# A change to a kernel

A Trainium2 kernel in Tile. Each change is traced through the code before it is run; then its result is given, and at the end why.

## The reference

~~~python
import numpy as np
def setup_inputs():
    batch, heads, seq, dim = (8, 12, 1024, 64)
    return {'Q': np.random.randn(batch, heads, seq, dim).astype(np.float32), 'K': np.random.randn(batch, heads, seq, dim).astype(np.float32), 'V': np.random.randn(batch, heads, seq, dim).astype(np.float32), 'stride': 64}
def reference(Q: np.ndarray, K: np.ndarray, V: np.ndarray, stride: int) -> np.ndarray:
    batch, heads, seq, dim = Q.shape
    scale = 1.0 / np.sqrt(dim)
    result = np.zeros_like(V)
    for i in range(seq):
        attend_positions = np.arange(0, seq, stride)
        q = Q[:, :, i:i + 1, :].copy()
        k = K[:, :, attend_positions, :].copy()
        v = V[:, :, attend_positions, :].copy()
        scores = np.einsum('bhqd,bhkd->bhqk', q, k) * scale
        weights = np.exp(scores - np.max(scores, axis=-1, keepdims=True))
        weights = weights / (np.sum(weights, axis=-1, keepdims=True) + 1e-10)
        result[:, :, i, :] = np.einsum('bhqk,bhkd->bhqd', weights, v)[:, :, 0, :]
    return result.astype(np.float32)
import numpy as _np_drawn
_drawn = setup_inputs
def setup_inputs():
    _np_drawn.random.seed(228257001)
    return _drawn()
~~~

## The kernel

This version passes the check below.

~~~python
import dataclasses
import math
from contextlib import ExitStack
import concourse.bass as bass
import concourse.tile as tile
from concourse import bass_utils, mybir
from concourse.masks import make_identity
from concourse._compat import with_exitstack
FP32 = mybir.dt.float32
BF16 = mybir.dt.bfloat16
I16 = mybir.dt.int16
I32 = mybir.dt.int32
AF = mybir.ActivationFunctionType
ALU = mybir.AluOpType
def _ap_with(ap: bass.AP, new_ap, extra_offset: int = 0) -> bass.AP:
    return dataclasses.replace(
        ap, ap=[list(p) for p in new_ap], offset=ap.offset + extra_offset
    )
def _copy(nc, out: bass.AP, in_: bass.AP):
    sides = [
        mybir.BassSymbolicTensorAccessPattern(
            ap=side.ap, dtype=side.dtype, bass_ap=side,
            is_dma=True, for_custom_bir_dma=True,
        )
        for side in (in_, out)
    ]
    return nc.sync.add_instruction(
        mybir.InstDMACopy(
            name=nc.get_next_instruction_name(), engine=mybir.EngineType.SP,
            ins=sides[:1], outs=sides[1:], queue="qSPDynamicHW",
            mode="Copy",
        )
    )
@with_exitstack
def kernel_body(
    ctx: ExitStack,
    tc: tile.TileContext,
    Q: bass.AP,
    K: bass.AP,
    V: bass.AP,
    stride: int,
    out: bass.AP,
):
    nc = tc.nc
    B, H, S, D = Q.shape
    NK = S // stride
    scale = 1.0 / math.sqrt(D)
    P = 128
    HG = 4
    NG = B * H // HG
    NC = NG // 2
    SD = S * D
    KW = P + NK
    assert B * H == NG * HG and S == 1024 and D == 64 and NK == 16
    QBUFS = 10
    OBUFS = 8
    const = ctx.enter_context(tc.tile_pool(name="const", bufs=1))
    qn_pool = ctx.enter_context(tc.tile_pool(name="qn", bufs=QBUFS))
    out_pool = ctx.enter_context(tc.tile_pool(name="outsb", bufs=OBUFS))
    qb_pool = ctx.enter_context(tc.tile_pool(name="qb", bufs=2))
    qt_pool = ctx.enter_context(tc.tile_pool(name="qt", bufs=2))
    rec_pool = ctx.enter_context(tc.tile_pool(name="rec", bufs=2))
    psum_sc = ctx.enter_context(tc.tile_pool(name="psc", bufs=2, space=bass.MemoryType.PSUM))
    psum_o = ctx.enter_context(tc.tile_pool(name="po", bufs=2, space=bass.MemoryType.PSUM))
    ctx.enter_context(tc.manual_schedule())
    k_raw = const.tile([P, NC, D], FP32, name="k_raw")
    v_raw = const.tile([P, NC, D], FP32, name="v_raw")
    kv_src = [[stride * D, P], [2 * HG * SD, NC], [1, D]]
    qn = {}
    def load(g):
        qn[g] = qn_pool.tile([P, 32 * D], FP32, name="qn", tag="qn")
        n = P if g < 2 else 32
        _copy(nc, qn[g], _ap_with(Q, [[HG * SD // n, n], [1, HG * SD // n]], g * HG * SD))
    nc.sync.dma_start(k_raw, _ap_with(K, kv_src))
    load(0)
    nc.sync.dma_start(v_raw, _ap_with(V, kv_src))
    for g in range(1, QBUFS):
        load(g)
    identity = const.tile([P, P], BF16, name="identity")
    make_identity(nc, identity)
    id_v = identity.rearrange("p (c b a k) -> p c b a k", c=2, b=2, a=2)
    perm_v = const.tile([P, 2, 2, 2, 2, NK], BF16, name="perm_v")
    iota_p = const.tile([P, 1], I16, name="iota_p")
    nc.gpsimd.iota(iota_p, pattern=[[0, 1]], base=0, channel_multiplier=1)
    col4 = const.tile([P, 4], I16, name="col4")
    nc.gpsimd.iota(col4, pattern=[[1, 4]], base=0, channel_multiplier=0)
    for c in range(2):
        for a in range(2):
            for e in range(2):
                nc.gpsimd.tensor_copy(
                    out=perm_v[:, c, a, :, e], in_=id_v[:, c, :, a]
                )
    k_t = const.tile([P, NG, 2, KW], BF16, name="k_t")
    nc.vector.memset(k_t[:, 0:8], 0.0)
    w_bufs = []
    for i in range(3):
        w = const.tile([P, 8, P], BF16, name=f"w{i}")
        nc.vector.memset(w, 0.0)
        w_bufs.append(w)
    nc.gpsimd.memset(k_t[:, 8:NG], 0.0)
    slot_i = const.tile([P, 1], I16, name="slot_i")
    nc.vector.tensor_scalar(
        out=slot_i, in0=iota_p, scalar1=4, scalar2=3,
        op0=ALU.logical_shift_right, op1=ALU.bitwise_and,
    )
    slot_f = const.tile([P, 1], FP32, name="slot_f")
    nc.vector.tensor_copy(out=slot_f, in_=slot_i)
    s_sel = const.tile([P, 4], BF16, name="s_sel")
    nc.vector.tensor_scalar(
        out=s_sel, in0=col4, scalar1=slot_f, scalar2=None, op0=ALU.is_equal
    )
    v_bufs = []
    for i in range(3):
        v = const.tile([P, 4 * D + 4], BF16, name=f"v{i}")
        nc.vector.tensor_copy(out=v[:, 4 * D :], in_=s_sel)
        v_bufs.append(v)
    mask = const.tile([P, 4, D], BF16, name="mask")
    nc.vector.tensor_copy(out=mask, in_=s_sel.unsqueeze(2).to_broadcast([P, 4, D]))
    k_bf = const.tile([P, NC, D], BF16, name="k_bf")
    k_r = const.tile([P, NC, D], BF16, name="k_r")
    v_bf = const.tile([P, NC, D], BF16, name="v_bf")
    v_rep = const.tile([P, NC, 2, D], BF16, name="v_rep")
    def key_rows(m):
        part = slice(4 * m, 4 * m + 4)
        nc.scalar.copy(k_bf[:, part], k_raw[:, part])
        nc.vector.transpose(
            k_r[:, part].rearrange("p n d -> p (n d)").bitcast(I32),
            k_bf[:, part].rearrange("p n d -> p (n d)").bitcast(I32),
        )
    def keys(m, c):
        for s in range(4):
            src, dst, col = 32 * (2 * c + s % 2), 32 * (2 * (s % 2) + s // 2), NK + 32 * s
            op = nc.vector.tensor_copy if m == 0 and s >= 2 else nc.scalar.copy
            op(
                k_t[dst : dst + 32, 8 * m + c : 8 * m + 8 : 2, :, col : col + NK],
                k_r[src : src + 32, 4 * m : 4 * m + 4].rearrange(
                    "p n (a k f) -> p a n f k", a=2, f=2
                )[:, s // 2],
            )
    def value_rows(n):
        for c in range(2):
            vp = psum_sc.tile([P, NC // 2, D], FP32, name="vp", tag="sc")
            nc.tensor.matmul(
                vp, lhsT=perm_v[:, c].rearrange("p a b e k -> p (a b e k)"),
                rhs=v_bf[:, 6 * n : 6 * n + 6], start=True, stop=True,
            )
            nc.vector.tensor_copy(out=v_rep[:, 6 * n : 6 * n + 6, c], in_=vp)
    qb, qt, wt, vb, rec, out_sb = {}, {}, {}, {}, {}, {}
    def values(g):
        vb[g] = v_bufs[g % 3]
        nc.gpsimd.tensor_tensor(
            out=vb[g][:, 0 : 4 * D].rearrange("p (s d) -> p s d", s=4), in0=mask,
            in1=v_rep[:, g // 2, g % 2].unsqueeze(1).to_broadcast([P, 4, D]),
            op=ALU.mult,
        )
    def cast(g):
        qb[g] = qb_pool.tile([P, 32 * D], BF16, name="qb", tag="qb")
        half = 16 * D
        nc.gpsimd.tensor_copy(out=qb[g][:, 0:half], in_=qn[g][:, 0:half])
        nc.scalar.copy(qb[g][:, half:], qn[g][:, half:])
    def transpose(g):
        qt[g] = qt_pool.tile([P, 32 * D], BF16, name="qt", tag="qt")
        nc.vector.transpose(qt[g].bitcast(I32), qb[g].bitcast(I32))
    def scores(g):
        sc = psum_sc.tile([P, 512], FP32, name="sc", tag="sc")
        q = qt[g]
        for e in range(2):
            for f in range(2):
                nc.tensor.matmul(
                    sc, lhsT=k_t[:, g, f, NK * (1 - e) : NK * (1 - e) + P],
                    rhs=_ap_with(
                        q, [q.ap[0], [D, 8], [16 * D, 2], [2, 32]],
                        extra_offset=8 * D * e + f,
                    ),
                    start=e + f == 0, stop=e + f == 2,
                )
        w = wt[g] = w_bufs[g % 3]
        for a in range(2):
            wa = w[64 * a : 64 * a + 64]
            nc.scalar.activation(
                out=_ap_with(wa, [wa.ap[0], [P, 8], [1, 2], [2, 32]], extra_offset=64 * a),
                in_=sc[64 * a : 64 * a + 64].rearrange("p (t x q) -> p t x q", t=8, x=2),
                func=AF.Exp, bias=0.0, scale=scale,
            )
    def outputs(g, c):
        if c == 0:
            out_sb[g] = out_pool.tile([P, 4, 8, D], FP32, name="out_sb", tag="out_sb")
            rec[g] = rec_pool.tile([P, 8, 4], FP32, name="rec", tag="rec")
        i0, n = ((0, 3), (3, 2), (5, 3))[c]
        ps = psum_o.tile([P, 3, 512], FP32, name="o_ps", tag="o")
        for i in range(n):
            nc.tensor.matmul(
                ps[:, i, 0 : 4 * D + 4], lhsT=wt[g][:, i0 + i], rhs=vb[g],
                start=True, stop=True,
            )
        r = rec[g][:, i0 : i0 + n]
        o = ps[:, 0:n, 0 : 4 * D].rearrange("p i (s d) -> p i s d", s=4)
        to = out_sb[g][:, :, i0 : i0 + n].rearrange("p s i d -> p i s d")
        by = r.unsqueeze(3).to_broadcast([P, n, 4, D])
        nc.vector.reciprocal(r, ps[:, 0:n, 4 * D : 4 * D + 4])
        if c < 2:
            nc.vector.tensor_tensor(out=to, in0=o, in1=by, op=ALU.mult)
        else:
            nc.scalar.copy(to, o)
            nc.gpsimd.tensor_tensor(out=to, in0=to, in1=by, op=ALU.mult)
    def store(g):
        o = out_sb[g]
        _copy(
            nc,
            _ap_with(out, [[16 * D, P], [2 * SD, 2], [1, 16 * D]], g * HG * SD),
            _ap_with(o, [o.ap[0], [1, 1], [1, 32 * D]]),
        )
    key_rows(0)
    keys(0, 0)
    cast(0)
    transpose(0)
    keys(0, 1)
    scores(0)
    cast(1)
    nc.vector.tensor_copy(out=v_bf, in_=v_raw)
    value_rows(0)
    values(0)
    values(1)
    transpose(1)
    cast(2)
    def ahead(g):
        if g + 2 < NG:
            transpose(g + 2)
        if g + 1 < NG:
            scores(g + 1)
        if g + 2 < NG:
            values(g + 2)
        if g + 3 < NG:
            cast(g + 3)
    for g in range(NG):
        if g > 0:
            ahead(g)
        for c in range(3):
            outputs(g, c)
        if g == 0:
            ahead(g)
        if g in (1, 5):
            key_rows(g // 4 + 1)
        if g in (2, 3, 6, 7):
            keys(g // 4 + 1, g % 4 - 2)
        if g == 4:
            value_rows(1)
        store(g)
        if g + QBUFS < NG:
            load(g + QBUFS)
_INS = ['Q', 'K', 'V', 'stride']
_OUTS = [((8, 12, 1024, 64), 'float32')]
_NUMBERS = {'stride': 64}
def kernel(**inputs):
    import numpy as _np
    import concourse.bacc as _bacc
    import concourse.tile as _tile
    from concourse import mybir as _mybir
    from concourse.bass_utils import run_bass_kernel_spmd as _run
    nc = _bacc.Bacc("TRN2", target_bir_lowering=False, num_devices=1)
    arrays, args = {}, []
    for name in _INS:
        if name in _NUMBERS:
            args.append(_NUMBERS[name])
            continue
        a = _np.ascontiguousarray(inputs[name])
        if a.dtype.kind in "iu":
            a = a.astype(_np.int64)
        arrays[f"in_{name}_dram"] = a
        args.append(nc.dram_tensor(f"in_{name}_dram", a.shape, _mybir.dt.from_np(a.dtype), kind="ExternalInput").ap())
    for i, (shape, dtype) in enumerate(_OUTS):
        dt = _mybir.dt.from_np(_np.dtype(dtype))
        args.append(nc.dram_tensor(f"out_{i}_dram", shape, dt, kind="ExternalOutput").ap())
    with _tile.TileContext(nc) as tc:
        kernel_body(tc, *args)
    r = _run(nc, [arrays], core_ids=[0])
    got = tuple(r.results[0][f"out_{i}_dram"] for i in range(len(_OUTS)))
    return got[0]
~~~

## The check

Each version is built for the chip and then run in the instruction-level simulator with its race detector on. The run must end, and the outputs must be finite and agree with the reference within bounds. A version can fail by a data race, a semaphore race, a deadlock, NaN or inf, wrong values, a read of memory that it has not written, or a refusal by the build. The simulator fills memory that was never written with NaN and refuses most reads of bytes that still belong to an earlier tile. Tile gives a tile its slot at its first write; tiles of one tag take their slots in the order in which the code first writes them, while other ready work may be reordered; a deadlock over slots is found when the kernel is built.

## Change 1, to the kernel above

~~~diff
--- before.py
+++ after.py
@@ -4,7 +4,6 @@
 import concourse.bass as bass
 import concourse.tile as tile
 from concourse import bass_utils, mybir
-from concourse.masks import make_identity
 from concourse._compat import with_exitstack
 FP32 = mybir.dt.float32
 BF16 = mybir.dt.bfloat16
@@ -31,6 +30,79 @@
             mode="Copy",
         )
     )
+class Program:
+    ENGINES = ("PE", "DVE", "ACT", "POOL", "SP")
+    def __init__(self, nc, tc):
+        self.nc, self.tc, self.ops = nc, tc, []
+        self.writer, self.readers = {}, {}
+    def op(self, engine, fn, reads=(), writes=(), after=(), lane=None):
+        i = len(self.ops)
+        deps, own = set(after), set()
+        for k in reads:
+            deps.add(self.writer.get(k))
+            own.add(self.writer.get(k))
+        for k in writes:
+            deps.update(self.readers.get(k, ()))
+            deps.add(self.writer.get(k))
+            own.add(self.writer.get(k))
+        deps.discard(None)
+        for k in reads:
+            self.readers.setdefault(k, []).append(i)
+        for k in writes:
+            self.writer[k], self.readers[k] = i, []
+        self.ops.append(dict(engine=engine, fn=fn, lane=lane or engine, deps=deps, own=own))
+        return i
+    def plan(self):
+        known = {e: {} for e in self.ENGINES}
+        before = {e: {} for e in self.ENGINES}
+        signals = set()
+        for i, o in enumerate(self.ops):
+            e, waits = o["engine"], []
+            for d in sorted(o["deps"], reverse=True):
+                p = self.ops[d]
+                if p["lane"] == e and (e == "PE" or d not in o["own"]):
+                    continue
+                if known[e].get(p["lane"], -1) >= d:
+                    continue
+                waits.append(d)
+                for k, v in p["done"].items():
+                    known[e][k] = max(known[e].get(k, -1), v)
+            o["waits"] = waits
+            signals.update(waits)
+            done = dict(known[e])
+            if o["lane"] == e:
+                for k, v in before[e].items():
+                    done[k] = max(done.get(k, -1), v)
+                before[e] = done
+            done[o["lane"]] = i
+            o["done"] = done
+        counts = {}
+        for i, o in enumerate(self.ops):
+            transfer = o["lane"] != o["engine"]
+            o["step"] = 16 if transfer else int(i in signals)
+            if o["step"]:
+                counts[o["lane"]] = counts.get(o["lane"], 0) + o["step"]
+            o["count"] = counts.get(o["lane"], 0)
+        return counts
+    def emit(self):
+        nc = self.nc
+        engines = {
+            "PE": nc.tensor, "DVE": nc.vector, "ACT": nc.scalar,
+            "POOL": nc.gpsimd, "SP": nc.sync,
+        }
+        counts = self.plan()
+        sems = {lane: self.tc.alloc_semaphore(f"at_{lane}") for lane in counts}
+        with self.tc.tile_critical(no_gpsimd_drain=True):
+            for o in self.ops:
+                for d in o["waits"]:
+                    p = self.ops[d]
+                    engines[o["engine"]].wait_ge(sems[p["lane"]], p["count"])
+                r = o["fn"]()
+                if o["step"]:
+                    r.then_inc(sems[o["lane"]], o["step"])
+            for lane, n in counts.items():
+                if lane.startswith("out"):
+                    nc.sync.wait_ge(sems[lane], n)
 @with_exitstack
 def kernel_body(
     ctx: ExitStack,
@@ -54,162 +126,189 @@
     assert B * H == NG * HG and S == 1024 and D == 64 and NK == 16
     QBUFS = 10
     OBUFS = 8
-    const = ctx.enter_context(tc.tile_pool(name="const", bufs=1))
-    qn_pool = ctx.enter_context(tc.tile_pool(name="qn", bufs=QBUFS))
-    out_pool = ctx.enter_context(tc.tile_pool(name="outsb", bufs=OBUFS))
-    qb_pool = ctx.enter_context(tc.tile_pool(name="qb", bufs=2))
-    qt_pool = ctx.enter_context(tc.tile_pool(name="qt", bufs=2))
-    rec_pool = ctx.enter_context(tc.tile_pool(name="rec", bufs=2))
-    psum_sc = ctx.enter_context(tc.tile_pool(name="psc", bufs=2, space=bass.MemoryType.PSUM))
-    psum_o = ctx.enter_context(tc.tile_pool(name="po", bufs=2, space=bass.MemoryType.PSUM))
-    ctx.enter_context(tc.manual_schedule())
-    k_raw = const.tile([P, NC, D], FP32, name="k_raw")
-    v_raw = const.tile([P, NC, D], FP32, name="v_raw")
+    sb = ctx.enter_context(tc.tile_pool(name="sb", bufs=1))
+    ps = ctx.enter_context(tc.tile_pool(name="ps", bufs=1, space=bass.MemoryType.PSUM))
+    k_raw = sb.tile([P, NC, D], FP32, name="k_raw")
+    v_raw = sb.tile([P, NC, D], FP32, name="v_raw")
+    qn = [sb.tile([P, 32 * D], FP32, name=f"qn{i}") for i in range(QBUFS)]
+    out_sb = [sb.tile([P, 4, 8, D], FP32, name=f"out_sb{i}") for i in range(OBUFS)]
+    qb = [sb.tile([P, 32 * D], BF16, name=f"qb{i}") for i in range(2)]
+    qt = [sb.tile([P, 32 * D], BF16, name=f"qt{i}") for i in range(2)]
+    rec = [sb.tile([P, 8, 4], FP32, name=f"rec{i}") for i in range(2)]
+    w_bufs = [sb.tile([P, 8, P], BF16, name=f"w{i}") for i in range(3)]
+    v_bufs = [sb.tile([P, 4 * D + 4], BF16, name=f"v{i}") for i in range(3)]
+    k_t = sb.tile([P, NG, 2, KW], BF16, name="k_t")
+    k_bf = sb.tile([P, NC, D], BF16, name="k_bf")
+    k_r = sb.tile([P, NC, D], BF16, name="k_r")
+    v_bf = sb.tile([P, NC, D], BF16, name="v_bf")
+    v_rep = sb.tile([P, NC, 2, D], BF16, name="v_rep")
+    identity = sb.tile([P, P], BF16, name="identity")
+    perm_v = sb.tile([P, 2, 2, 2, 2, NK], BF16, name="perm_v")
+    iota_p = sb.tile([P, 1], I16, name="iota_p")
+    col4 = sb.tile([P, 4], I16, name="col4")
+    slot_i = sb.tile([P, 1], I16, name="slot_i")
+    slot_f = sb.tile([P, 1], FP32, name="slot_f")
+    s_sel = sb.tile([P, 4], BF16, name="s_sel")
+    mask = sb.tile([P, 4, D], BF16, name="mask")
+    sc_ps = [ps.tile([P, 512], FP32, name=f"sc{i}") for i in range(2)]
+    o_ps = [ps.tile([P, 3, 512], FP32, name=f"o{i}") for i in range(2)]
+    prog = Program(nc, tc)
+    op = prog.op
+    sc_turn, o_turn = [0], [0]
+    def load(g):
+        n = P if g < 2 else 32
+        op("SP", lambda: _copy(
+            nc, qn[g % QBUFS],
+            _ap_with(Q, [[HG * SD // n, n], [1, HG * SD // n]], g * HG * SD),
+        ), writes=[f"qn{g % QBUFS}"], lane=f"q{g % QBUFS}")
     kv_src = [[stride * D, P], [2 * HG * SD, NC], [1, D]]
-    qn = {}
-    def load(g):
-        qn[g] = qn_pool.tile([P, 32 * D], FP32, name="qn", tag="qn")
-        n = P if g < 2 else 32
-        _copy(nc, qn[g], _ap_with(Q, [[HG * SD // n, n], [1, HG * SD // n]], g * HG * SD))
-    nc.sync.dma_start(k_raw, _ap_with(K, kv_src))
+    def load_rows(name, tile_, src):
+        op("SP", lambda: nc.sync.dma_start(tile_, _ap_with(src, kv_src)),
+           writes=[name], lane=name)
+    load_rows("k_raw", k_raw, K)
     load(0)
-    nc.sync.dma_start(v_raw, _ap_with(V, kv_src))
+    load_rows("v_raw", v_raw, V)
     for g in range(1, QBUFS):
         load(g)
-    identity = const.tile([P, P], BF16, name="identity")
-    make_identity(nc, identity)
+    op("POOL", lambda: nc.gpsimd.iota(iota_p, pattern=[[0, 1]], base=0, channel_multiplier=1),
+       writes=["iota_p"])
+    op("POOL", lambda: nc.gpsimd.iota(col4, pattern=[[1, 4]], base=0, channel_multiplier=0),
+       writes=["col4"])
+    op("POOL", lambda: nc.gpsimd.memset(identity, 0.0), writes=["identity"])
+    op("POOL", lambda: nc.gpsimd.affine_select(
+        out=identity, in_=identity, compare_op=ALU.not_equal, fill=1.0, base=0,
+        pattern=[[-1, P]], channel_multiplier=1,
+    ), reads=["identity"], writes=["identity"])
     id_v = identity.rearrange("p (c b a k) -> p c b a k", c=2, b=2, a=2)
-    perm_v = const.tile([P, 2, 2, 2, 2, NK], BF16, name="perm_v")
-    iota_p = const.tile([P, 1], I16, name="iota_p")
-    nc.gpsimd.iota(iota_p, pattern=[[0, 1]], base=0, channel_multiplier=1)
-    col4 = const.tile([P, 4], I16, name="col4")
-    nc.gpsimd.iota(col4, pattern=[[1, 4]], base=0, channel_multiplier=0)
     for c in range(2):
         for a in range(2):
             for e in range(2):
-                nc.gpsimd.tensor_copy(
+                op("POOL", lambda c=c, a=a, e=e: nc.gpsimd.tensor_copy(
                     out=perm_v[:, c, a, :, e], in_=id_v[:, c, :, a]
-                )
-    k_t = const.tile([P, NG, 2, KW], BF16, name="k_t")
-    nc.vector.memset(k_t[:, 0:8], 0.0)
-    w_bufs = []
+                ), reads=["identity"], writes=[f"perm{c}{a}{e}"])
+    first = range(8)
+    op("DVE", lambda: nc.vector.memset(k_t[:, 0:8], 0.0),
+       writes=[f"k_t0{c}{s}" for c in range(2) for s in range(4)])
     for i in range(3):
-        w = const.tile([P, 8, P], BF16, name=f"w{i}")
-        nc.vector.memset(w, 0.0)
-        w_bufs.append(w)
-    nc.gpsimd.memset(k_t[:, 8:NG], 0.0)
-    slot_i = const.tile([P, 1], I16, name="slot_i")
-    nc.vector.tensor_scalar(
+        op("DVE", lambda i=i: nc.vector.memset(w_bufs[i], 0.0), writes=[f"w{i}{a}" for a in range(2)])
+    op("POOL", lambda: nc.gpsimd.memset(k_t[:, 8:NG], 0.0),
+       writes=[f"k_t{m}{c}{s}" for m in (1, 2) for c in range(2) for s in range(4)])
+    op("DVE", lambda: nc.vector.tensor_scalar(
         out=slot_i, in0=iota_p, scalar1=4, scalar2=3,
         op0=ALU.logical_shift_right, op1=ALU.bitwise_and,
-    )
-    slot_f = const.tile([P, 1], FP32, name="slot_f")
-    nc.vector.tensor_copy(out=slot_f, in_=slot_i)
-    s_sel = const.tile([P, 4], BF16, name="s_sel")
-    nc.vector.tensor_scalar(
+    ), reads=["iota_p"], writes=["slot_i"])
+    op("DVE", lambda: nc.vector.tensor_copy(out=slot_f, in_=slot_i), reads=["slot_i"], writes=["slot_f"])
+    op("DVE", lambda: nc.vector.tensor_scalar(
         out=s_sel, in0=col4, scalar1=slot_f, scalar2=None, op0=ALU.is_equal
-    )
-    v_bufs = []
+    ), reads=["col4", "slot_f"], writes=["s_sel"])
     for i in range(3):
-        v = const.tile([P, 4 * D + 4], BF16, name=f"v{i}")
-        nc.vector.tensor_copy(out=v[:, 4 * D :], in_=s_sel)
-        v_bufs.append(v)
-    mask = const.tile([P, 4, D], BF16, name="mask")
-    nc.vector.tensor_copy(out=mask, in_=s_sel.unsqueeze(2).to_broadcast([P, 4, D]))
-    k_bf = const.tile([P, NC, D], BF16, name="k_bf")
-    k_r = const.tile([P, NC, D], BF16, name="k_r")
-    v_bf = const.tile([P, NC, D], BF16, name="v_bf")
-    v_rep = const.tile([P, NC, 2, D], BF16, name="v_rep")
+        op("DVE", lambda i=i: nc.vector.tensor_copy(out=v_bufs[i][:, 4 * D :], in_=s_sel),
+           reads=["s_sel"], writes=[f"v{i}s"])
+    op("DVE", lambda: nc.vector.tensor_copy(
+        out=mask, in_=s_sel.unsqueeze(2).to_broadcast([P, 4, D])
+    ), reads=["s_sel"], writes=["mask"])
     def key_rows(m):
         part = slice(4 * m, 4 * m + 4)
-        nc.scalar.copy(k_bf[:, part], k_raw[:, part])
-        nc.vector.transpose(
+        op("ACT", lambda: nc.scalar.copy(k_bf[:, part], k_raw[:, part]),
+           reads=["k_raw"], writes=[f"k_bf{m}"])
+        op("DVE", lambda: nc.vector.transpose(
             k_r[:, part].rearrange("p n d -> p (n d)").bitcast(I32),
             k_bf[:, part].rearrange("p n d -> p (n d)").bitcast(I32),
-        )
+        ), reads=[f"k_bf{m}"], writes=[f"k_r{m}"])
     def keys(m, c):
         for s in range(4):
             src, dst, col = 32 * (2 * c + s % 2), 32 * (2 * (s % 2) + s // 2), NK + 32 * s
-            op = nc.vector.tensor_copy if m == 0 and s >= 2 else nc.scalar.copy
-            op(
+            e, fn = ("DVE", nc.vector.tensor_copy) if m == 0 and s >= 2 else ("ACT", nc.scalar.copy)
+            op(e, lambda fn=fn, s=s, src=src, dst=dst, col=col: fn(
                 k_t[dst : dst + 32, 8 * m + c : 8 * m + 8 : 2, :, col : col + NK],
                 k_r[src : src + 32, 4 * m : 4 * m + 4].rearrange(
                     "p n (a k f) -> p a n f k", a=2, f=2
                 )[:, s // 2],
-            )
+            ), reads=[f"k_r{m}"], writes=[f"k_t{m}{c}{s}"])
+    def sc_buf():
+        sc_turn[0] += 1
+        return sc_turn[0] % 2
     def value_rows(n):
         for c in range(2):
-            vp = psum_sc.tile([P, NC // 2, D], FP32, name="vp", tag="sc")
-            nc.tensor.matmul(
+            b = sc_buf()
+            vp = sc_ps[b][:, 0 : NC // 2 * D].rearrange("p (n d) -> p n d", d=D)
+            op("PE", lambda vp=vp, c=c: nc.tensor.matmul(
                 vp, lhsT=perm_v[:, c].rearrange("p a b e k -> p (a b e k)"),
                 rhs=v_bf[:, 6 * n : 6 * n + 6], start=True, stop=True,
-            )
-            nc.vector.tensor_copy(out=v_rep[:, 6 * n : 6 * n + 6, c], in_=vp)
-    qb, qt, wt, vb, rec, out_sb = {}, {}, {}, {}, {}, {}
+            ), reads=["v_bf"] + [f"perm{c}{a}{e}" for a in range(2) for e in range(2)],
+               writes=[f"sc{b}0", f"sc{b}1"])
+            op("DVE", lambda vp=vp, c=c: nc.vector.tensor_copy(
+                out=v_rep[:, 6 * n : 6 * n + 6, c], in_=vp
+            ), reads=[f"sc{b}0", f"sc{b}1"], writes=[f"v_rep{n}{c}"])
     def values(g):
-        vb[g] = v_bufs[g % 3]
-        nc.gpsimd.tensor_tensor(
-            out=vb[g][:, 0 : 4 * D].rearrange("p (s d) -> p s d", s=4), in0=mask,
+        v = v_bufs[g % 3]
+        op("POOL", lambda: nc.gpsimd.tensor_tensor(
+            out=v[:, 0 : 4 * D].rearrange("p (s d) -> p s d", s=4), in0=mask,
             in1=v_rep[:, g // 2, g % 2].unsqueeze(1).to_broadcast([P, 4, D]),
             op=ALU.mult,
-        )
+        ), reads=["mask", f"v_rep{g // 12}{g % 2}"], writes=[f"v{g % 3}"])
+    half = 16 * D
     def cast(g):
-        qb[g] = qb_pool.tile([P, 32 * D], BF16, name="qb", tag="qb")
-        half = 16 * D
-        nc.gpsimd.tensor_copy(out=qb[g][:, 0:half], in_=qn[g][:, 0:half])
-        nc.scalar.copy(qb[g][:, half:], qn[g][:, half:])
+        q, b = qn[g % QBUFS], qb[g % 2]
+        op("POOL", lambda: nc.gpsimd.tensor_copy(out=b[:, 0:half], in_=q[:, 0:half]),
+           reads=[f"qn{g % QBUFS}"], writes=[f"qb{g % 2}0"])
+        op("ACT", lambda: nc.scalar.copy(b[:, half:], q[:, half:]),
+           reads=[f"qn{g % QBUFS}"], writes=[f"qb{g % 2}1"])
     def transpose(g):
-        qt[g] = qt_pool.tile([P, 32 * D], BF16, name="qt", tag="qt")
-        nc.vector.transpose(qt[g].bitcast(I32), qb[g].bitcast(I32))
+        op("DVE", lambda: nc.vector.transpose(qt[g % 2].bitcast(I32), qb[g % 2].bitcast(I32)),
+           reads=[f"qb{g % 2}0", f"qb{g % 2}1"], writes=[f"qt{g % 2}"])
     def scores(g):
-        sc = psum_sc.tile([P, 512], FP32, name="sc", tag="sc")
-        q = qt[g]
+        s = sc_buf()
+        sc, q, w = sc_ps[s], qt[g % 2], w_bufs[g % 3]
         for e in range(2):
             for f in range(2):
-                nc.tensor.matmul(
+                op("PE", lambda e=e, f=f: nc.tensor.matmul(
                     sc, lhsT=k_t[:, g, f, NK * (1 - e) : NK * (1 - e) + P],
                     rhs=_ap_with(
                         q, [q.ap[0], [D, 8], [16 * D, 2], [2, 32]],
                         extra_offset=8 * D * e + f,
                     ),
                     start=e + f == 0, stop=e + f == 2,
-                )
-        w = wt[g] = w_bufs[g % 3]
+                ), reads=[f"qt{g % 2}"] + [f"k_t{g // 8}{g % 2}{i}" for i in range(4)],
+                   writes=[f"sc{s}0", f"sc{s}1"])
         for a in range(2):
             wa = w[64 * a : 64 * a + 64]
-            nc.scalar.activation(
+            op("ACT", lambda a=a, wa=wa: nc.scalar.activation(
                 out=_ap_with(wa, [wa.ap[0], [P, 8], [1, 2], [2, 32]], extra_offset=64 * a),
                 in_=sc[64 * a : 64 * a + 64].rearrange("p (t x q) -> p t x q", t=8, x=2),
                 func=AF.Exp, bias=0.0, scale=scale,
-            )
+            ), reads=[f"sc{s}{a}"], writes=[f"w{g % 3}{a}"])
     def outputs(g, c):
-        if c == 0:
-            out_sb[g] = out_pool.tile([P, 4, 8, D], FP32, name="out_sb", tag="out_sb")
-            rec[g] = rec_pool.tile([P, 8, 4], FP32, name="rec", tag="rec")
         i0, n = ((0, 3), (3, 2), (5, 3))[c]
-        ps = psum_o.tile([P, 3, 512], FP32, name="o_ps", tag="o")
+        t = o_turn[0] % 2
+        o_turn[0] += 1
+        o_buf, o_key, to_key = o_ps[t], f"o{t}", f"out{g % OBUFS}{c}"
+        w, v, slot = w_bufs[g % 3], v_bufs[g % 3], out_sb[g % OBUFS]
         for i in range(n):
-            nc.tensor.matmul(
-                ps[:, i, 0 : 4 * D + 4], lhsT=wt[g][:, i0 + i], rhs=vb[g],
-                start=True, stop=True,
-            )
-        r = rec[g][:, i0 : i0 + n]
-        o = ps[:, 0:n, 0 : 4 * D].rearrange("p i (s d) -> p i s d", s=4)
-        to = out_sb[g][:, :, i0 : i0 + n].rearrange("p s i d -> p i s d")
+            op("PE", lambda i=i: nc.tensor.matmul(
+                o_buf[:, i, 0 : 4 * D + 4], lhsT=w[:, i0 + i], rhs=v, start=True, stop=True,
+            ), reads=[f"w{g % 3}0", f"w{g % 3}1", f"v{g % 3}", f"v{g % 3}s"], writes=[o_key])
+        r = rec[g % 2][:, i0 : i0 + n]
+        o = o_buf[:, 0:n, 0 : 4 * D].rearrange("p i (s d) -> p i s d", s=4)
+        to = slot[:, :, i0 : i0 + n].rearrange("p s i d -> p i s d")
         by = r.unsqueeze(3).to_broadcast([P, n, 4, D])
-        nc.vector.reciprocal(r, ps[:, 0:n, 4 * D : 4 * D + 4])
+        r_key = f"rec{g % 2}{c}"
+        op("DVE", lambda: nc.vector.reciprocal(r, o_buf[:, 0:n, 4 * D : 4 * D + 4]),
+           reads=[o_key], writes=[r_key])
         if c < 2:
-            nc.vector.tensor_tensor(out=to, in0=o, in1=by, op=ALU.mult)
+            op("DVE", lambda: nc.vector.tensor_tensor(out=to, in0=o, in1=by, op=ALU.mult),
+               reads=[o_key, r_key], writes=[to_key])
         else:
-            nc.scalar.copy(to, o)
-            nc.gpsimd.tensor_tensor(out=to, in0=to, in1=by, op=ALU.mult)
+            op("ACT", lambda: nc.scalar.copy(to, o), reads=[o_key], writes=[to_key])
+            op("POOL", lambda: nc.gpsimd.tensor_tensor(out=to, in0=to, in1=by, op=ALU.mult),
+               reads=[to_key, r_key], writes=[to_key])
     def store(g):
-        o = out_sb[g]
-        _copy(
+        o = out_sb[g % OBUFS]
+        op("SP", lambda: _copy(
             nc,
             _ap_with(out, [[16 * D, P], [2 * SD, 2], [1, 16 * D]], g * HG * SD),
             _ap_with(o, [o.ap[0], [1, 1], [1, 32 * D]]),
-        )
+        ), reads=[f"out{g % OBUFS}{c}" for c in range(3)], lane=f"out{g % OBUFS}")
     key_rows(0)
     keys(0, 0)
     cast(0)
@@ -217,7 +316,7 @@
     keys(0, 1)
     scores(0)
     cast(1)
-    nc.vector.tensor_copy(out=v_bf, in_=v_raw)
+    op("DVE", lambda: nc.vector.tensor_copy(out=v_bf, in_=v_raw), reads=["v_raw"], writes=["v_bf"])
     value_rows(0)
     values(0)
     values(1)
@@ -248,6 +347,7 @@
         store(g)
         if g + QBUFS < NG:
             load(g + QBUFS)
+    prog.emit()
 _INS = ['Q', 'K', 'V', 'stride']
 _OUTS = [((8, 12, 1024, 64), 'float32')]
 _NUMBERS = {'stride': 64}
~~~

### Trace

1. The diff, hunk by hunk:
 - The import of `make_identity` goes.
 - `Program` arrives. `op` records reads and writes by string key, `plan` picks waits, and `emit` issues everything inside `tile_critical` with one semaphore per lane.
 - The rotating pools become fixed tiles: 10 `qn`, 8 `out_sb`, 2 each of `qb`, `qt`, `rec`, plus PSUM `sc0/1` and `o0/1`.
 - Loads get lanes `q0..q9`, `k_raw`, `v_raw`.
 - The identity becomes a memset plus `affine_select`.
 - Setup, keys, values, casts, scores, outputs and stores are each wrapped in `op` with keys. The `v_bf` copy is wrapped too.
 - `prog.emit()` ends the body.

2. Space. Each `o` tile is 3 × 2 KiB, so two take 6 banks; the two `sc` tiles take 2, filling 8 of 8. SBUF keeps the old buffer counts: about 80 KiB `qn`, 64 `out_sb`, 16 `qb`/`qt`, 13.5 `k_t`, 6 raw, 6 `w`, and under 12 for the rest. That is near 197 KiB against about 208, and no tile grew.

3. Does `plan` drop a needed wait? It skips a dependency only when `p["lane"] == e and (e == "PE" or d not in o["own"])`, so read-after-write and write-after-write on DVE, ACT and POOL still wait. The skipped same-engine cases are write-after-read, plus everything on PE. The Trainium skill states strict FIFO for ACT and DVE, and PSUM writes landing in issue order for TensorE. For POOL it warns that cores are not barriered between instructions, but here no write-after-read pair has both of its instructions on POOL.

4. Is `known` sound? A wait on `d` merges `p["done"]`, which holds what `d`'s engine knew at issue, earlier compute on that engine, and `d` itself. A DMA does not merge `before["SP"]`, so no FIFO completion is claimed between transfers. That matches the skill's statement that DMAs are not completion-ordered per issuing engine.

5. Semaphore values. Lane `q0` serves g = 0, 10, 20, counts 16, 32, 48. Load 10 writes `qn0`, whose readers are the POOL and ACT casts of g = 0, and both waited for 16. Only one transfer per lane is therefore in flight. Lane `out0` serves g = 0, 8, 16: the writers of `out00..out02` at g = 8 wait for store 0, and store 8 waits for those writers. The last lines wait for 48 on every `out` lane. No early count is met by two transfers.

6. Deadlock? Every dependency index is smaller than the op's own, and `emit` issues in list order, so waits point backwards only. `signals` marks each waited compute op, giving it step 1. No cycle exists.

7. Setup. `identity` is zeroed, then `affine_select` fills 1.0 where p - j is 0, with a wait between through key `identity`. The eight copies write `perm{c}{a}{e}`, and `value_rows` reads the four of its c. `iota_p`, `slot_i`, `slot_f`, `s_sel`, `mask` and `v{i}s` are each written under the name that is read.

8. Key names against bytes. `keys(m, c)` writes groups `8*m+c` in steps of 2; `scores(g)` reads `k_t{g//8}{g%2}` for all four s. For g = 0, `k_t00*` comes from the DVE memset and then the copies. For g = 8, scores is issued at `ahead(7)`, after `keys(1,0)` at g = 2 and `keys(1,1)` at g = 3. For g = 23, `k_t21*` was finished at g = 7. `values(12)` reads `v_rep10`, from `value_rows(1)` at g = 4. Every read has an earlier writer.

9. Late binding of lambdas? Loop variables are bound as defaults (`e=e, f=f`, `i=i`, `c=c`, `s=s`); the other captured names belong to one call of the function. This holds for `load(g)` too, since `n` and `g` are parameters or locals of that call.

10. `scores` banks. The first PE write of `sc{s}` takes the readers of `sc{s}0` and `sc{s}1`, so it follows both activations two turns earlier or the `vp` copy on DVE. Both activations run on ACT. No second reading engine touches an `sc` bank at the same time. The start and stop flags are unchanged: e = f = 0 starts and e + f = 2 stops.

11. `outputs` banks, c = 0 at g = 0: three matmuls write `o0`, then DVE runs reciprocal and multiply. With c = 1, `o1` has the same shape. The next use of `o0`, at c = 2, waits for its DVE readers. Is c = 2 equally closed? The lines are `reads=[o_key], writes=[r_key]` on DVE, then `op("ACT", lambda: nc.scalar.copy(to, o), reads=[o_key], writes=[to_key])`.

12. Following that pair: reads add only `self.writer.get(k)`, so both depend on the last matmul of `o0` and not on one another. The ACT copy's `to_key` brings only the older store and writers of that slot. `after` could carry an order, but no caller passes it. POOL joins the two only afterwards, through `r_key` and `to_key`.

13. The reciprocal reads columns 256..259 of the three banks of the tile on all 128 partitions; the copy reads columns 0..255 of the same banks. The Trainium skill says any two different engines on one bank and quadrant collide, ScalarE-read with VectorE-read included, even on disjoint columns. Before, Tile's bank tracking ordered same-bank pairs on two engines; the critical block leaves that to these keys. With one PE wait releasing both, overlap is natural. It recurs for all 24 groups, alternating `o0` and `o1`.

14. Remaining: PE rewriting an `o` tile waits for both readers, since both are in `readers`. DVE two-SBUF-input quadrant trouble does not arise, because the DVE multiply has in0 in PSUM and in1 at partition 0.

15. Weighing. Key names, counts and bank reuse by writers close. The open place is the unordered DVE and ACT access to one `o` tile at c = 2, first met at g = 0. The values would still be right if the checker ignores read pairs, which is the main doubt. The forecast is a PSUM bank conflict reported as a race.

Verdict before the run: it fails with a data race (chance of passing: 42 in 100).

### Result

The version failed with a data race.

~~~text
PsumBankConflict: PSUM bank conflict (core 0): Activation READ(o0_108) and the earlier DVE READ(o0_108) both use PSUM bank 2, partitions 0-31, and nothing orders them: the earlier instruction is DVE instruction #26 and engine Activation is only synchronized with DVE instructions through #23.
Prior Instruction I-230 : DVE Reciprocal wait:S[at_PE]>=6 out=[dt.float32@rec0_85_set+20:[[32, 128], [1, 12]]] in=[dt.float32@o0_108_set+256:[[1536, 128], [512, 3], [1, 4]]]  update:S[at_DVE]++1
Current Instruction I-232 : ACT TensorCopy wait:S[at_PE]>=6 out=[dt.float32@out_sb0_73_set+320:[[2048, 128], [64, 3], [512, 4], [1, 64]]] in=[dt.float32@o0_108_set:[[1536, 128], [512, 3], [1, 256]]]  update:S[at_ACT]++1
~~~

## Trying a fix

Step 13 found it: I-230, the DVE reciprocal, and I-232, the ACT copy of `o0_108`, both wait only for `S[at_PE]>=6`; ACT knows DVE only through #23, not #26. The copy must also depend on `r_key`, which the reciprocal writes, so both engines never read bank 2 together.

~~~diff
--- before.py
+++ after.py
@@ -300,5 +300,5 @@
                reads=[o_key, r_key], writes=[to_key])
         else:
-            op("ACT", lambda: nc.scalar.copy(to, o), reads=[o_key], writes=[to_key])
+            op("ACT", lambda: nc.scalar.copy(to, o), reads=[o_key, r_key], writes=[to_key])
             op("POOL", lambda: nc.gpsimd.tensor_tensor(out=to, in0=to, in1=by, op=ALU.mult),
                reads=[to_key, r_key], writes=[to_key])
~~~

The copy now waits for the reciprocal's DVE count, and that reciprocal already waited for the last matmul, so dropping the direct PE wait stays sound. The same line serves all 24 groups. The dependency points backwards, adds no tile and closes no cycle; PE still waits for the ACT copy before reusing the banks. Other `sc` and `o` reads by two engines are separated by PE writes. The remaining risk is a later fault that this early stop hid. Chance of passing: 88 in 100.

The patched version passed the check.

The pass confirms the order of reciprocal before copy; the patched version was not run on a chip. This cures the fault: ACT starts its read only after DVE's reciprocal completes. It gives up the overlap of the two reads. The copy does not use `rec`, so `r_key` stands for order alone, and the later wait of `rec`'s writer on the copy was already implied by the POOL multiply.

## Why change 1 failed

The deciding rule is in the Trainium skill's PSUM page: two engines must not access one bank and quadrant at once, reads included. Recording both instructions as readers of `o_key` does not express it, since two readers of one key get no order between them. Before the change, Tile's own same-bank tracking protected this pair. If the reads overlap on a chip, the skill measures `PSUM_COLLISION` and wrong data for ScalarE-read with VectorE-read.

The trace in hindsight. The forecast was right, and steps 11 to 13 decided it.

Step 3 is false in "skips a dependency only when": `plan` also skips when `known[e].get(p["lane"], -1) >= d`, so a same-engine read-after-write can go without a fresh wait once a merge has covered it. Step 4 treats that second skip and finds it sound, so nothing changes.

The result settles the doubt of step 15: the checker does object to two reads. The pass of the patched version shows that no second fault stood behind this one in the check.

To carry over. When Tile's tracking is replaced by hand-written dependency keys, check each PSUM bank and quadrant that two engines access: a reader-writer scheme by itself orders neither two reads of one key nor accesses under different keys, yet two engines must not be in one bank and quadrant at the same time.
